# A change to a kernel

A Trainium2 kernel in raw Bass. Each change is traced through the code before it is run; then its result is given, and at the end why.

## The inputs

From the reference program:

~~~python
D_MODEL = 1024
BATCH = 1
SEQ = 512
DEPTH = 1
CHUNK = 64
N_META = 16
BLOCK = math.gcd(N_META, CHUNK)
N_MIXERS = 2
N_LAYERS_A = (DEPTH + N_MIXERS - 1) // N_MIXERS
N_LAYERS_B = DEPTH // N_MIXERS
EPS = 1e-6
D_FF = 2816
A_HEADS = 8
A_DK = D_MODEL // 2 // A_HEADS
A_DV = D_MODEL // A_HEADS
A_CONV = 4
A_QK = A_HEADS * A_DK
A_V = A_HEADS * A_DV
A_COLS = 2 * A_QK + 2 * A_V + 2 * A_HEADS
B_HEADS = 8
B_DK = 128
B_DV = D_MODEL // B_HEADS
B_F = B_HEADS * B_DK
B_I = B_HEADS * B_DV
B_COLS = 2 * B_F + 2 * B_I
MLA_HEADS = 8
Q_LORA_RANK = 256
KV_LORA_RANK = 128
QK_NOPE_DIM = 64
QK_ROPE_DIM = 32
V_HEAD_DIM = 64
MLA_SCALE = (QK_NOPE_DIM + QK_ROPE_DIM) ** -0.5
Q_BLOCK = 128
RET_HEADS = 8
RET_HEAD_DIM = 64
RET_CHUNK = 128
D_MIX = MLA_HEADS * V_HEAD_DIM + RET_HEADS * RET_HEAD_DIM
ROPE_THETA = 10000.0
D_IN = sum(IN_SIZES)
SPLIT_POINTS = tuple(int(s) for s in np.cumsum(IN_SIZES)[:-1])
_drawn_inputs = setup_inputs
def setup_inputs(seed=0):
    out = dict(first_inputs(seed))
    for name, value in second_inputs(seed + 1).items():
        if name != "x":
            out[name + "_2"] = value
    return out
def setup_inputs(seed=0):
    import zlib
    import numpy as np
    out = dict(_drawn_inputs(seed))
    spreads = {}
    factors = {'a_conv_b': 3.867,
     'ffn1_norm_2': 8.0,
     'mix_norm_2': 5.395,
     'q_norm_2': 8.0,
     'kv_norm_2': 8.0,
     'ffn2_norm_2': 23.261}
    for name, (base, spread) in spreads.items():
        noise = np.random.default_rng([zlib.crc32(name.encode()), seed]).standard_normal(out[name].shape)
        drawn = base * np.exp(spread * noise) if base else spread * noise
        out[name] = __import__('jax').numpy.asarray(drawn.astype(out[name].dtype))
    for name, factor in factors.items():
        out[name] = (out[name] * factor).astype(out[name].dtype)
    return out
~~~

## The kernel

This version passes the check below. Parts that the changes do not touch are left out, as marked.

~~~python
from contextlib import ExitStack
import numpy as np
import concourse.bass as bass
from concourse import mybir
F32 = mybir.dt.float32
F32R = mybir.dt.float32r
I32 = mybir.dt.int32
ACT = mybir.ActivationFunctionType
ALU = mybir.AluOpType
AX_X = mybir.AxisListType.X
P = 128
D = 1024
KD = D // P
META = 16
SEQ = 512
TOK = META + SEQ
HALF = TOK // 2
DFF = 2816
KF = DFF // P
EPS = 1e-6
CH = SEQ // P
HEADS = 8
A_DK = 64
# ... lines 24 to 29 stand in the diff
RET_DIM = 64
RET = HEADS * RET_DIM
ROPE_THETA = 10000.0
WIN = SEQ + SEQ - P
SLOTS = 4
UNIT = 1024
STARTED = 1
AHEAD = SLOTS - 1
# ... lines 38 to 48 left out
for _name, _cols in [("ident", P), ("ones", P), ("tri", P), ("selcol", HEADS * HEADS),
                     ("perm", P), ("permpe", QK_DIM), ("block", P), ("invf", 2), ("relpos", WIN), ("relneg", WIN)]:
    CONST[_name] = slice(_n, _n + _cols)
    _n += _cols
NCONST = _n
def constants():
# ... lines 55 to 67 left out
    for b in range(P // RET_DIM):
        rows = slice(b * RET_DIM, (b + 1) * RET_DIM)
# ... lines 70 to 78 left out
def program(nc, dram, out, stop=99):
    ctx = ExitStack()
    def sb(name, shape, dt=F32):
        return ctx.enter_context(nc.sbuf_tensor(name, shape, dt))
    def region(tensors):
        with ExitStack() as r:
            return {n: r.enter_context(nc.sbuf_tensor(n, s, dt)) for n, s, dt in tensors}
# ... lines 86 to 89 left out
    def sems(stage, names):
        return {n: ctx.enter_context(nc.semaphore(f"{stage}_{n}")) for n in names}
    hT = sb("hT", [P, KD * TOK])
    raw = sb("raw", [P, SLOTS, UNIT])
    whi = sb("whi", [P, SLOTS, UNIT], F32R)
    wlo = sb("wlo", [P, SLOTS, UNIT], F32R)
    wa = sb("wa", [P, 2 * TOK])
    wb = sb("wb", [P, 2 * TOK])
    sq = sb("sq", [P, 2 * TOK])
    acc = sb("acc", [P, TOK])
    rbc = sb("rbc", [P, TOK])
# ... lines 101 to 128 left out
    m1r = region([(n + "_r", shape, F32R) for n, shape, _ in m1_all])
# ... lines 130 to 142 left out
    ps = ctx.enter_context(nc.psum_tensor("ps", [P, 8, 512], F32))
    def cols(n):
        return (0, TOK) if n == TOK else (META, SEQ)
    def tile(buf, k, n, start=0):
        o, w = cols(n)
        ap = buf[:, bass.ds(k * TOK + o, w)]
        return ap.rearrange("p (a n) -> p a n", a=2) if n == TOK else ap
    def bank(b, n, rows=P):
        return ps[0:rows, b:b + 2, 0:HALF] if n == TOK else ps[0:rows, b, :]
    def pieces(b, n):
        if n == TOK:
            return [(ps[:, b + c, 0:HALF], HALF * c, HALF) for c in range(2)]
        return [(ps[:, b, :], META, SEQ)]
    def gain(name, k):
        return vec[:, VEC[name] + k:VEC[name] + k + 1]
    def kcols(w, c0, n, k0=0, kn=KD):
        return w[k0 * P:(k0 + kn) * P, c0:c0 + n].rearrange("(k p) n -> p k n", p=P)
    FFN_PIECES = [(0, 8), (8, 8), (16, KF - 16)]
    NU_UP, NU_DOWN = 2 * KF, KD * len(FFN_PIECES)
    NU_FFN = NU_UP + NU_DOWN
    w1, w2 = dram["a_w_in"][0], dram["w_in_2"][0]
# ... lines 164 to 170 stand in the diff
    c_kv, c_kpe = Q_RANK, Q_RANK + KV_RANK
    c_rq = c_kpe + ROPE_DIM
    c_rk, c_rv, c_rg = c_rq + RET, c_rq + 2 * RET, c_rq + 3 * RET
    units2 = [kcols(w2, m * P, P) for m in range(2)] + [kcols(w2, c_kv, P), kcols(w2, c_kpe, ROPE_DIM)]
    units2 += [kcols(w2, c + m * P, P) for c in (c_rq, c_rk) for m in range(4)]
    units2 += [kcols(w2, c_rv, 512, 2 * j, 2) for j in range(4)]
    units2 += [kcols(w2, c_rg + m * P, P) for m in range(4)]
    units2 += [kcols(dram["w_uq_2"][0], 384 * j, 384, 0, 2) for j in range(2)]
    units2 += [kcols(dram["w_ukv_2"][0], 0, 1024, 0, 1)]
    units2 += [kcols(dram["w_o_2"][0], m * P, P) for m in range(8)]
    f_in, f_out = dram["ffn_w_in"][0], dram["ffn_w_out"][0]
    FFNS = [
# ... lines 183 to 189 left out
    U_M1 = NU_FFN
    FFNS[0]["u0"] = 0
    FFNS[1]["u0"] = U_M1 + len(units1)
# ... lines 193 to 196 left out
    assert UNITS % SLOTS == 0
    raw_loaded = [ctx.enter_context(nc.semaphore(f"raw_loaded{s}")) for s in range(SLOTS)]
    hi_done, lo_done, unit_done = (ctx.enter_context(nc.semaphore(n)) for n in ("hi_done", "lo_done", "unit_done"))
    def slot_view(buf, u, a, n):
        return buf[:, u % SLOTS, 0:a * n].rearrange("p (a n) -> p a n", a=a)
    init = sems("init", ["x0", "x1", "x2", "x3", "meta", "ident", "gains", "vecs", "const", "turned", "h_ready", "eps"])
    NORM = ["sq_ready", "summed", "hi_ready", "x_ready"]
    OUTP = ["v_ready", "sq_ready", "acc_done"]
    norm_s, out_s = sems("norm", NORM), sems("out", OUTP)
    res_s = sems("res", ["t_ready", "h_ready"])
    ffn_s = sems("ffn", ["gate_scaled", "silu_done", "banks_free", "product", "hi_ready", "hid_ready"])
    r_s = sems("rms", ["sums", "root", "recip", "spread", "ready"])
    norm_at = [dict(sq_ready=KD * i, summed=i, hi_ready=KD * i, x_ready=KD * i) for i in range(6)]
    out_at = [dict(v_ready=(KD + 2) * i, sq_ready=KD * i, acc_done=(KD + 2) * i) for i in range(6)]
    res_at = [dict(t_ready=KD * i, h_ready=KD * i) for i in range(3)]
    ffn_at = [dict(gate_scaled=KF * i, silu_done=KF * i, banks_free=(KF + 2) * i, product=KF * i, hi_ready=KF * i,
                   hid_ready=(KF + 2) * i) for i in range(4)]
    N0, R0, N1, R1, N2, R2, N3, N4, N5, N6 = range(10)
# ... lines 215 to 221 stand in the diff
    a2 = sems("mix2", ["const", "pos", "decay", "raw_ready", "swapped", "swap_used", "roped", "angle", "trig",
                       "csq", "cstat", "croot", "cnorm", "chi", "csplit", "rg_ready", "rv_ready", "lg1", "lg2", "lg_ready",
                       "arg", "dec_ready", "dots", "RS_ready", "o_done", "ob_ready", "mean", "cent", "csq2",
                       "var", "rroot", "r_ready", "r_hi", "r_split", "dec_used"])
    a3 = sems("mla", ["q_part", "cosine", "q_raw", "swapped", "q_ready", "k_part", "k_ready", "kpe_ready", "v_part",
                      "v_ready", "dots", "max_ready", "P_exp", "P_ready", "turned", "PT_act", "PT_dve",
                      "o_done", "o_hi", "o_split"])
    fin_s = sems("fin", ["t_ready", "turned", "kept_act", "stored"])
    steps = {e: ctx.enter_context(nc.semaphore(f"{e}_step")) for e in ("dve", "act")}
    step_count = {"dve": 0, "act": 0}
    def link(e, name, ins):
        step_count[name] += 1
        ins.then_inc(steps[name], 1)
        e.wait_ge(steps[name], step_count[name])
    def load_ffn(sp, f):
        u0 = f["u0"]
        first = 0
        if u0 == 0:
            for j in range(SLOTS):
                src = kcols(f["gate"] if j % 2 == 0 else f["up"], (f["gc"] if j % 2 == 0 else f["uc"]) + (j // 2) * P, P)
                sp.dma_start(slot_view(raw, j, KD, P), src).then_inc(raw_loaded[j], 16)
            first = 1
        with sp.Fori(first, KF // 2) as i:
            for j in range(4):
                u = u0 + j
                sp.wait_ge(lo_done, 4 * i + (u - SLOTS + 1))
                w, c = (f["gate"], f["gc"]) if j % 2 == 0 else (f["up"], f["uc"])
                src = w.rearrange("(k p) n -> p k n", p=P)[:, :, bass.ds(i * (2 * P) + (c + (j // 2) * P), P)]
                sp.dma_start(slot_view(raw, u, KD, P), src).then_inc(raw_loaded[u % SLOTS], 16)
        u0 += NU_UP
        with sp.Fori(0, 2) as i:
            for j in range(4):
                for q, (k0, kn) in enumerate(FFN_PIECES):
                    u = u0 + 3 * j + q
                    sp.wait_ge(lo_done, 12 * i + (u - SLOTS + 1))
                    src = f["down"][k0 * P:(k0 + kn) * P, :].rearrange("(k p) n -> p k n", p=P)
                    sp.dma_start(slot_view(raw, u, kn, P), src[:, :, bass.ds(i * (4 * P) + j * P, P)]) \
                      .then_inc(raw_loaded[u % SLOTS], 16)
    def load_units(sp, u0, units):
# ... lines 261 to 266 stand in the diff
            sp.dma_start(x_tok[:, c, :], dram["x"][0, c * P:(c + 1) * P, :]).then_inc(init[f"x{c}"], 16)
        load_ffn(sp, FFNS[0])
        load_units(sp, U_M1, units1)
        load_ffn(sp, FFNS[1])
        load_ffn(sp, FFNS[2])
        load_units(sp, U_M2, units2)
        load_ffn(sp, FFNS[3])
        for c in range(CH):
            sp.wait_ge(fin_s["kept_act"], 2 * (c + 1))
            sp.dma_start(out[0, c * P:(c + 1) * P, :], fin["otok"][:, c, :]).then_inc(fin_s["stored"], 16)
        sp.wait_ge(fin_s["stored"], 16 * CH)
    def pool_lo(pool, u0, u1):
        def lo(u, r=0):
            pool.wait_ge(hi_done, SLOTS * r + (u + 1))
            pool.tensor_tensor(wlo[:, u % SLOTS, :], raw[:, u % SLOTS, :], whi[:, u % SLOTS, :].bitcast(F32),
                               ALU.subtract).then_inc(lo_done, 1)
        whole = (u1 - u0) // SLOTS
        if whole > 0:
            with pool.Fori(0, whole) as r:
                for j in range(SLOTS):
                    lo(u0 + j, r)
# ... lines 288 to 294 stand in the diff
        for h in range(HEADS):
            for q, (j, w) in enumerate(S_PARTS):
                e = e_tile(h, j, None, w)
                pool.wait_ge(a1["S_hi"], 3 * h + q + 1)
                pool.tensor_tensor(e_tile(h, j, m1r["E_r"], w), e, e_tile(h, j, Shi, w).bitcast(F32), ALU.subtract) \
                    .then_inc(a1["S_split"], 1)
# ... lines 301 to 304 left out
    def pool_rope(pool):
        rows = slice(NOPE, QK_DIM)
# ... lines 307 to 312 left out
    def prog_gpsimd(pool):
        u = 0
        for i, (start, n) in enumerate(((U_M1, TOK), (FFNS[1]["u0"], SEQ), (FFNS[2]["u0"], SEQ))):
            if i == 1:
                pool_lo(pool, u, U_M1 + 25 + AHEAD)
                u = U_M1 + 25 + AHEAD
# ... lines 319 to 329 left out
        pool_lo(pool, U_M2 + 20 + AHEAD, UNITS)
    cursor = [0]
    def split_hi(act, u, reg=None, stride=0):
        s = u % SLOTS
        if reg is None:
# ... lines 335 to 340 stand in the diff
            act.wait_ge(raw_loaded[s], reg * (16 * stride // SLOTS) + 16 * (u // SLOTS + 1))
            act.wait_ge(unit_done, STARTED + reg * stride + (u - SLOTS + 1))
        act.activation(whi[:, s, :], raw[:, s, :], ACT.Copy).then_inc(hi_done, 1)
    def split_to(act, last):
        while cursor[0] <= min(last + AHEAD, UNITS - 1):
            split_hi(act, cursor[0])
            cursor[0] += 1
    def act_root(act, i):
        at, n = r_at[i], R_TOK.get(i, SEQ)
        c0 = 0 if n == TOK else 1
        act.wait_ge(r_s["sums"], at["sums"] + 1)
        act.activation(rcol[:, c0:], ps[:, 7, c0:CH + 1], ACT.Sqrt, scale=1.0 / D, bias=eps[:, :]) \
           .then_inc(r_s["root"], 1)
# ... lines 354 to 359 stand in the diff
    def act_norm(act, i, n, source, offset, squares, name, g0):
        s, at = norm_s, norm_at[i]
        for k in range(KD):
            act.wait_ge(source, offset + k + 1)
            act.activation(tile(xhi, k, n), tile(hT, k, n), ACT.Copy, scale=gain(name, g0 + k)) \
               .then_inc(s["hi_ready"], 1)
            if squares:
                act.activation(tile(sqbuf, k, n), tile(hT, k, n), ACT.Square).then_inc(s["sq_ready"], 1)
    def act_ffn(act, i):
        f, s, at = FFNS[i], ffn_s, ffn_at[i]
        n, u0 = f["n"], f["u0"]
        def gated(r, b):
            act.wait_ge(s["gate_scaled"], at["gate_scaled"] + r * 2 + (b + 1))
            act.activation(tile(wa, b, n), tile(wa, b, n), ACT.Silu).then_inc(s["silu_done"], 1)
            act.wait_ge(s["product"], at["product"] + r * 2 + (b + 1))
# ... lines 375 to 380 left out
                for e in (2 * b + AHEAD, 2 * b + AHEAD + 1):
                    split_hi(act, u0 + e, r, 4)
                gated(r, b)
        cursor[0] += NU_UP - 4
    def act_out(act, i, n, add, u0, per):
# ... lines 386 to 392 stand in the diff
            else:
                act.wait_ge(unit_done, STARTED + d * per + (u0 + per * (j + 1)))
                value = out_bank(i, j % 4, n)
            act.activation(tile(sq, j % 2, n), value, ACT.Square).then_inc(s["sq_ready"], 1)
        if u0 + 8 * per >= UNITS:
# ... lines 398 to 407 left out
    def act_mlstm(act):
        s, u0 = a1, U_M1
        for m in range(8):
            split_to(act, u0 + m)
            if m >= 1:
                act.wait_ge(s["conv_done"], m)
                act.activation(m1["qkT"][:, (m - 1) * TOK:m * TOK], cacc((m - 1) % 2), ACT.Silu) \
                   .then_inc(s["qk_ready"], 1)
        act.wait_ge(s["conv_done"], 8)
        act.activation(m1["qkT"][:, 7 * TOK:8 * TOK], cacc(1), ACT.Silu).then_inc(s["qk_ready"], 1)
        split_to(act, u0 + 8)
        act.wait_ge(s["neg_abs"], 1)
        link(act, "act", act.activation(gc, gc, ACT.Exp))
        act.activation(gc, gc, ACT.Ln, bias=ones[0:HEADS, 0:1]).then_inc(s["softplus"], 1)
        for n in range(2):
            split_to(act, u0 + 9 + 4 * n + 3)
            act.wait_ge(unit_done, STARTED + u0 + 9 + 4 * n + 4)
            for c in V_ORDER:
                hi, _, bank_, r = v_part(n, c)
                act.activation(hi, bank_, ACT.Copy, scale=r).then_inc(s["v_ready"], 1)
# ... lines 428 to 433 left out
        act.wait_ge(s["const"], 32)
        act.activation(m1r["selcol_r"][:, :], m1["selcol"][:, :], ACT.Copy).then_inc(s["qk_hi"], 1)
        act.wait_ge(unit_done, STARTED + u0 + 25)
# ... lines 437 to 460 left out
    def act_mix2(act):
        s, u0 = a2, U_M2
# ... lines 463 to 465 left out
        for e in range(12):
            split_to(act, u0 + e)
            if e == 1:
                for k in range(2):
                    act.wait_ge(s["raw_ready"], k + 1)
                    act.activation(sq[:, k * TOK:k * TOK + SEQ], m2["cq"][:, k, :], ACT.Square).then_inc(s["csq"], 1)
            if e == 2:
                act.wait_ge(s["raw_ready"], 3)
                act.wait_ge(s["cstat"], 1)
                act.activation(sq[:, 0:SEQ], m2["ckv"][:, :], ACT.Square).then_inc(s["csq"], 1)
# ... lines 476 to 493 left out
        act.wait_ge(unit_done, STARTED + u0 + 16)
# ... lines 495 to 514 left out
        for h in range(2, HEADS + 1):
            m = h // 2 - 1
            if h % 2 == 0:
                act.wait_ge(s["o_done"], m + 1)
                act.activation(tile(wa, m % 2, SEQ), ps[:, m % 2, :], ACT.Copy).then_inc(s["ob_ready"], 1)
            if h + 1 < HEADS:
                decays(h + 1)
            if h % 2 == 0:
                act.wait_ge(s["cent"], m + 1)
                act.activation(tile(sq, m % 2, SEQ), tile(wa, m % 2, SEQ), ACT.Square).then_inc(s["csq2"], 1)
# ... lines 525 to 527 left out
    def act_deviation(act, m):
        act.wait_ge(a2["var"], m + 1)
        link(act, "act", act.activation(rbc[:, 0:SEQ], ps[:, 7, :], ACT.Ln, bias=eps[:, :]))
        act.activation(rbc[:, 0:SEQ], rbc[:, 0:SEQ], ACT.Exp, scale=-0.5).then_inc(a2["rroot"], 1)
    def act_ret_hi(act, m):
        act.wait_ge(a2["r_ready"], m + 1)
        act.activation(tile(xhi, 4 + m, SEQ), tile(wa, m % 2, SEQ), ACT.Copy).then_inc(a2["r_hi"], 1)
    def act_mla(act):
        s, u0 = a3, U_M2 + 20
        act.wait_ge(a2["dec_used"], CH * HEADS)
        for h in range(HEADS):
# ... lines 539 to 543 left out
            if h % 4 == 3:
                act.wait_ge(unit_done, STARTED + u0 + h // 4 + 1)
# ... lines 546 to 551 left out
        for c in range(CH):
            if c < CH - 1:
                act.wait_ge(s["v_part"], c + 1)
            else:
                act.wait_ge(unit_done, STARTED + u0 + 3)
            act.activation(m3["vm"][:, c, :], ps[:, 6 + c % 2, :], ACT.Copy).then_inc(s["v_ready"], 1)
# ... lines 558 to 588 left out
    def prog_scalar(act):
        act.dma_start(ident[:, :], dram["const"][:, CONST["ident"]]).then_inc(init["ident"], 16)
# ... lines 591 to 595 left out
        for name, n in VEC_ROWS:
            src = rows[name] if name in rows else dram[name].rearrange("a (k p) -> (a k) p", p=P)
            act.dma_start(vrows[VEC[name]:VEC[name] + n, :], src).then_inc(init["gains" if name == "norm_gains" else "vecs"], 16)
            if name == "norm_gains":
                act.dma_start(meta_tok[:, :], dram["meta_tokens"]).then_inc(init["meta"], 16)
        act.dma_start(ones[:, :], dram["const"][:, CONST["ones"]]).then_inc(init["const"], 16)
        act.dma_start(gateb[:, :], dram["a_gate_b"].rearrange("a (t h) -> h (a t)", t=2),
                      allow_slow_non_contiguous=True).then_inc(init["const"], 16)
# ... lines 604 to 613 left out
        for name in ("tri", "selcol"):
            act.dma_start(m1[name][:, :], dram["const"][:, CONST[name]]).then_inc(a1["const"], 16)
# ... lines 616 to 632 left out
        for name in ("permpe", "perm", "block", "invf", "relpos", "relneg"):
            act.dma_start(m2[name][:, :], dram["const"][:, CONST[name]]).then_inc(a2["const"], 16)
# ... lines 635 to 642 left out
        act_norm(act, 5, SEQ, out_s["v_ready"], out_at[4]["v_ready"] + 2, False, "ffn2_norm_2", 0)
# ... lines 644 to 648 left out
        act.wait_ge(r_s["recip"], r_at[N6]["recip"] + 1)
# ... lines 650 to 664 left out
    S_PART_OF = [1, 2, 3, 3, 3]
    def v_part(n, c):
        rows, j = (META, 0) if c < 0 else (P, c + 1)
        hi, lo = ((m1["vm_hi"], m1["vm_lo"]) if c < 0 else (m1["v_hi"][:, c], m1["v_lo"][:, c]))
        half = slice(n * 512, (n + 1) * 512)
        return hi[:, half], lo[:, half], ps[0:rows, V_BANK[n][c], :], rcol[0:rows, j:j + 1]
# ... lines 671 to 677 stand in the diff
        c0 = 0 if n == TOK else 1
        v.wait_ge(s["root"], at["root"] + 1)
        v.reciprocal(rcol[:, c0:], rcol[:, c0:]).then_inc(s["recip"], 1)
    def r_ready(v, i):
        v.wait_ge(r_s["ready"], r_at[i]["ready"] + (2 if i in R_TOK else 1))
    def lo_of_x(v, i, k, n, name, g0):
        v.wait_ge(norm_s["hi_ready"], norm_at[i]["hi_ready"] + k + 1)
        v.scalar_tensor_tensor(out=tile(xlo, k, n), in0=tile(hT, k, n), scalar=gain(name, g0 + k),
                               in1=tile(xhi, k, n).bitcast(F32), op0=ALU.mult, op1=ALU.subtract) \
         .then_inc(norm_s["x_ready"], 1)
    def sum_square(v, i, k, n):
        def add(a, b, *needs):
# ... lines 690 to 692 left out
            return v.tensor_tensor(tile(sqbuf, a, n), tile(sqbuf, a, n), tile(sqbuf, b, n), ALU.add) \
                    .then_inc(steps["dve"], 1)
        if k % 2 == 1:
            v.wait_ge(norm_s["sq_ready"], norm_at[i]["sq_ready"] + k + 1)
            add(k - 1, k)
        if k % 4 == 3:
            add(k - 3, k - 1, step_count["dve"])
# ... lines 700 to 707 left out
    def dve_ffn(v, i, rms):
        f, s, at, n, u0 = FFNS[i], ffn_s, ffn_at[i], FFNS[i]["n"], FFNS[i]["u0"]
        r_ready(v, rms)
        with v.Fori(0, KF // 2) as r:
            for b in range(2):
                v.wait_ge(unit_done, STARTED + r * 4 + (u0 + 2 * b + 1))
                v.wait_ge(s["banks_free"], at["banks_free"] + r * 2 + (b + 1))
                v.tensor_tensor(tile(wa, b, n), bank(2 * b if n == TOK else b, n), tile(rbc, 0, n), ALU.mult) \
                 .then_inc(s["gate_scaled"], 1)
                v.wait_ge(s["silu_done"], at["silu_done"] + r * 2 + (b + 1))
                v.wait_ge(unit_done, STARTED + r * 4 + (u0 + 2 * b + 2))
                v.wait_ge(s["hid_ready"], at["hid_ready"] + r * 2 + (b + 1))
                v.tensor_tensor(tile(wb, b, n), tile(wa, b, n), bank(4 + 2 * b if n == TOK else 2 + b, n), ALU.mult) \
                 .then_inc(s["banks_free"], 1)
                v.wait_ge(s["banks_free"], at["banks_free"] + r * 2 + (b + 3))
                v.tensor_tensor(tile(wb, b, n), tile(wb, b, n), tile(rbc, 0, n), ALU.mult).then_inc(s["product"], 1)
                v.wait_ge(s["hi_ready"], at["hi_ready"] + r * 2 + (b + 1))
                v.tensor_tensor(tile(hid_lo, r * 2 + b, n), tile(wb, b, n),
                                tile(hid_hi, r * 2 + b, n).bitcast(F32), ALU.subtract).then_inc(s["hid_ready"], 1)
    def free_ffn(v):
# ... lines 728 to 734 stand in the diff
        with v.Fori(0, 2) as r:
            for j in range(4):
                if add is not None:
                    v.wait_ge(unit_done, STARTED + r * (4 * per) + (u0 + per * (j + 1)))
# ... lines 739 to 757 stand in the diff
                v.tensor_tensor(tile(wa, k % 2, n), tile(value, k, n), tile(rbc, 0, n), ALU.mult).then_inc(s["t_ready"], 1)
            if k >= 2:
                lo_of_x(v, norm, k - 2, n, name, g0)
    def dve_mlstm(v):
        s, u0 = a1, U_M1
        v.wait_ge(norm_s["x_ready"], norm_at[1]["x_ready"] + KD)
        v.memset(zpad(0)[:, 0:3], 0.0)
        v.memset(zpad(1)[:, 0:3], 0.0)
        v.memset(go, 1.0).then_inc(s["pad"], 1)
        v.wait_ge(s["pad"], 1)
        r_ready(v, N1)
        for m in range(8):
            b = m % 2
            v.wait_ge(unit_done, STARTED + u0 + m + 1)
            if m >= 2:
                v.wait_ge(s["conv_done"], m - 1)
            v.tensor_tensor(zpad(b)[:, 3:3 + TOK].rearrange("p (a n) -> p a n", a=2), bank(2 * (m % 3), TOK),
                            tile(rbc, 0, TOK), ALU.mult).then_inc(s["z_ready"], 1)
            v.wait_ge(s["z_ready"], m + 1)
            if m >= 2:
                v.wait_ge(s["qk_ready"], m - 1)
            w = [gain("a_conv_w", 8 * j + m) for j in range(CONV)]
            link(v, "dve", v.tensor_scalar(cacc(b), zpad(b)[:, 3:3 + TOK], w[3], gain("a_conv_b", m), ALU.mult, ALU.add))
            for j in (2, 1):
                link(v, "dve", v.scalar_tensor_tensor(out=cacc(b), in0=zpad(b)[:, j:j + TOK], scalar=w[j], in1=cacc(b),
                                                      op0=ALU.mult, op1=ALU.add))
            v.scalar_tensor_tensor(out=cacc(b), in0=zpad(b)[:, 0:TOK], scalar=w[0], in1=cacc(b), op0=ALU.mult,
# ... lines 785 to 793 stand in the diff
        v.scalar_tensor_tensor(out=gc, in0=gb, scalar=-1.0, in1=gb, op0=ALU.mult, op1=ALU.min).then_inc(s["neg_abs"], 1)
        v.wait_ge(s["softplus"], 1)
        link(v, "dve", v.scalar_tensor_tensor(out=gb, in0=gb, scalar=0.0, in1=gc, op0=ALU.min, op1=ALU.subtract))
        link(v, "dve", v.tensor_tensor_scan(gc, go, gb, 0.0, ALU.mult, ALU.add))
        link(v, "dve", v.tensor_tensor(ga, ga, gc, ALU.subtract))
        link(v, "dve", v.tensor_tensor_scan(gb, ga, ga, 0.0, ALU.max, ALU.max))
        link(v, "dve", v.tensor_tensor(gc, gc, gb, ALU.add))
# ... lines 801 to 803 left out
        for n in range(2):
            for q, c in enumerate(V_ORDER):
                hi, lo, bank_, r = v_part(n, c)
                v.wait_ge(s["v_ready"], 5 * n + q + 1)
# ... lines 808 to 810 left out
        link(v, "dve", v.tensor_copy(m1["acol"][0:META, 0:HEADS], ps[0:META, 3, 0:HEADS]))
        v.tensor_copy(m1["acol"][:, HEADS:], ps[:, 3, HEADS:(CH + 1) * HEADS]).then_inc(s["acol_ready"], 1)
        v.tensor_copy(m1["mcol"][:, :], ps[:, 3, (CH + 1) * HEADS:(2 * CH + 1) * HEADS]).then_inc(s["acol_ready"], 1)
        for m in range(8):
            v.wait_ge(unit_done, STARTED + u0 + 17 + m + 1)
            v.tensor_tensor(tile(m1["y"], m, SEQ), ps[:, 1 + m % 2, :], rbc[:, META:TOK], ALU.mult).then_inc(s["og_raw"], 1)
# ... lines 817 to 827 left out
        v.wait_ge(a1["const"], 32)
# ... lines 829 to 871 left out
    def dve_normed(v, m):
        ob = tile(wa, m % 2, SEQ)
        v.wait_ge(a2["rroot"], m + 1)
        v.tensor_tensor(ob, ob, rbc[:, 0:SEQ], ALU.mult).then_inc(a2["r_ready"], 1)
# ... lines 876 to 881 left out
    def dve_mix2(v):
        s, u0 = a2, U_M2
# ... lines 884 to 887 left out
        v.wait_ge(s["const"], 96)
# ... lines 889 to 908 left out
        def rope(r):
# ... lines 910 to 919 left out
            v.tensor_tensor(x, x, tmp, ALU.add).then_inc(s["roped"], 1)
# ... lines 921 to 924 left out
        def leave(e):
            rows = ROPE_DIM if e == 3 else P
            v.wait_ge(unit_done, STARTED + u0 + at_unit[e] + 1)
            dst = raws[at_unit[e]]
            v.scalar_tensor_tensor(out=dst, in0=ps[0:rows, mix_bank(e), :], scalar=RET_DIM ** -0.5 if 8 <= e < 12 else 1.0,
                                   in1=rbc[0:rows, META:TOK], op0=ALU.mult, op1=ALU.mult).then_inc(s["raw_ready"], 1)
        def latents(step):
            if step == 0:
                v.wait_ge(s["croot"], 2)
                for k in range(3):
                    x = latent(k)[0]
                    r0 = 0 if k < 2 else TOK
                    v.scalar_tensor_tensor(out=x, in0=x, scalar=gain("q_norm_2", k) if k < 2 else gain("kv_norm_2", 0),
                                           in1=wb[:, r0:r0 + SEQ], op0=ALU.mult, op1=ALU.mult).then_inc(s["cnorm"], 1)
# ... lines 939 to 964 left out
        def gate(m):
# ... lines 966 to 968 left out
            link(v, "dve", v.tensor_tensor(ob, ob, m2["rg"][:, m, :], ALU.mult))
# ... lines 970 to 973 left out
        after = {}
# ... lines 975 to 993 left out
    def dve_mla(v):
        s, u0 = a3, U_M2 + 20
        rows = slice(NOPE, QK_DIM)
        for h in range(HEADS):
# ... lines 998 to 1001 left out
            link(v, "dve", v.tensor_tensor(tmp, m3["sinm"][rows, :], ps[rows, 2 + h % 2, :], ALU.mult))
            v.wait_ge(s["cosine"], h + 1)
            v.tensor_tensor(x, x, tmp, ALU.add).then_inc(s["q_ready"], 1)
            v.tensor_copy(m3["kT"][rows, h, :], m3["kpe"][rows, :]).then_inc(s["kpe_ready"], 1)
            if h == 1:
# ... lines 1007 to 1012 stand in the diff
            link(v, "dve", v.reduce_max(small[:, 24 + c:25 + c], ps[:, c % 2, :], AX_X))
            if h >= 1:
                v.wait_ge(s["P_exp"], g - CH + 1)
            v.tensor_scalar(small[:, c:c + 1], small[:, 24 + c:25 + c], -MLA_SCALE, None, ALU.mult) \
             .then_inc(s["max_ready"], 1)
        def scale(h, c):
            v.wait_ge(s["P_exp"], CH * h + c + 1)
            link(v, "dve", v.reciprocal(small[:, 16 + c:17 + c], small[:, 8 + c:9 + c]))
# ... lines 1021 to 1052 left out
    def prog_vector(v):
# ... lines 1054 to 1056 left out
        v.tensor_copy(vec[:, 0:NGAINS], ps[:, 5, 0:NGAINS]).then_inc(init["h_ready"], 1)
        hv = hT[:, :].rearrange("p (k t) -> p k t", k=KD)
        v.wait_ge(init["turned"], 2)
        link(v, "dve", v.tensor_copy(hv[:, :, 0:META], ps[:, 4, 0:KD * META].rearrange("p (k t) -> p k t", k=KD)))
        for k in range(KD):
            v.wait_ge(init["turned"], 3 + k)
            v.tensor_copy(hv[:, k, META:TOK], ps[:, k % 4, :]).then_inc(init["h_ready"], 1)
        v.wait_ge(init["turned"], KD + 3)
        v.tensor_copy(vec[:, NGAINS:], ps[:, 5, NGAINS:NVEC]).then_inc(init["h_ready"], 1)
# ... lines 1066 to 1068 left out
        free_out(v, 0, TOK)
        dve_ffn(v, 0, N0)
        dve_out(v, 0, TOK, ybuf, NU_UP, 3, gains=(8, 0.5))
# ... lines 1072 to 1077 left out
        dve_out(v, 1, SEQ, m1["y"], U_M1 + 25, 1, gains=(24, 1.0))
        dve_rms(v, R1)
        free_ffn(v)
        dve_res(v, 1, SEQ, m1["y"], R1, 2, "norm_gains", 32)
# ... lines 1082 to 1084 left out
        free_out(v, 2, SEQ)
        dve_ffn(v, 1, N2)
        dve_out(v, 2, SEQ, ybuf, FFNS[1]["u0"] + NU_UP, 3, gains=(40, 0.5))
        dve_rms(v, R2)
        free_ffn(v)
        dve_res(v, 2, SEQ, ybuf, R2, 3, "ffn1_norm_2", 0)
        for k in range(1, KD):
            sum_square(v, 3, k, SEQ)
        dve_rms(v, N3)
        free_out(v, 3, SEQ)
        dve_ffn(v, 2, N3)
        dve_out(v, 3, SEQ, hT, FFNS[2]["u0"] + NU_UP, 3, add=0.5)
# ... lines 1097 to 1103 stand in the diff
        dve_norm(v, 5, SEQ, "ffn2_norm_2", 0)
        dve_rms(v, N5)
        free_out(v, 5, SEQ)
        dve_ffn(v, 3, N5)
        dve_out(v, 5, SEQ, hT, FFNS[3]["u0"] + NU_UP, 3, add=0.5)
        for k in range(KD):
            v.tensor_scalar(fin["fin"][:, k, :], tile(hT, k, SEQ), gain("final_norm_2", k), None, ALU.mult) \
             .then_inc(fin_s["t_ready"], 1)
        dve_rms(v, N6)
    NORM_OF_FFN = [0, 2, 3, 5]
    def out_bank(i, j, n):
        return bank(2 * (j % 2) if n == TOK else j % 2 + (0 if i == 1 else 4), n)
    def product(pe, outs, lhs, rhs, first, last):
        n = 0
        for l, r in ((0, 0), (0, 1), (1, 0)):
            for o, x in zip(outs, rhs):
                ins = pe.matmul(o, lhs[l], x[r], start=first and n == 0, stop=last and n == 2)
            n += 1
        return ins
    def w_tile(u, k, n=P, c0=0, width=P):
        return [w[:, u % SLOTS, k * n + c0:k * n + c0 + width] for w in (whi, wlo)]
    def x_cols(k, o, w):
        return [x[:, k * TOK + o:k * TOK + o + w] for x in (xhi, xlo)]
    def project(pe, b, n, u, norm=None, width=P, wn=P):
        for k in range(KD):
            if norm is not None:
                pe.wait_ge(norm_s["x_ready"], norm_at[norm]["x_ready"] + k + 1)
            p = pieces(b, n)
            ins = product(pe, [o[0:width] for o, _, _ in p], w_tile(u, k, wn, 0, width), [x_cols(k, o, w) for _, o, w in p],
                          k == 0, k == KD - 1)
        return ins
    def column_sums(pe, sources, n):
        chunks = ([(0, 0)] if n == TOK else []) + [(c + 1, META + c * P) for c in range(CH)]
        for c, o in chunks:
            for q, (buf, o0) in enumerate(sources):
                ins = pe.matmul(ps[:, 7, c:c + 1], buf[:, o0 + o:o0 + o + P], ones[:, 0:1], start=q == 0,
                                stop=q == len(sources) - 1, skip_group_check=True)
# ... lines 1141 to 1147 stand in the diff
    def first_tiles(pe, norm, n, banks, units):
        for k in range(KD):
            pe.wait_ge(norm_s["x_ready"], norm_at[norm]["x_ready"] + k + 1)
            for b, u in zip(banks, units):
                if k == 0:
                    pe.wait_ge(lo_done, u + 1)
                p = pieces(b, n)
                ins = product(pe, [o for o, _, _ in p], w_tile(u, k), [x_cols(k, o, w) for _, o, w in p], k == 0, k == KD - 1)
                if k == KD - 1:
                    ins.then_inc(unit_done, 1)
    def spread(pe, rms):
        pe.wait_ge(r_s["recip"], r_at[rms]["recip"] + 1)
        if rms in R_TOK:
# ... lines 1161 to 1163 left out
        ins.then_inc(r_s["spread"], 1)
    def pe_ffn(pe, i, norm, rms, acc_of=None):
        f, s, at, n, u0 = FFNS[i], ffn_s, ffn_at[i], FFNS[i]["n"], FFNS[i]["u0"]
        def unit(r, b, g, between=None):
            u = u0 + 2 * b + g
            pe.wait_ge(lo_done, r * 4 + (u + 1))
            pe.wait_ge(s["banks_free"], at["banks_free"] + r * 2 + (b + 1))
            p = pieces((4 * g + 2 * b) if n == TOK else (2 * g + b), n)
            for k in range(KD):
                if between is not None:
                    between(k)
                ins = product(pe, [o for o, _, _ in p], w_tile(u, k), [x_cols(k, o, w) for _, o, w in p],
                              k == 0, k == KD - 1)
            ins.then_inc(unit_done, 1)
        def operand(k):
            pe.wait_ge(norm_s["x_ready"], norm_at[norm]["x_ready"] + k + 1)
        def sums(k):
            if k == (1 if n == TOK else KD - 2):
                sum_norm(pe, norm, n)
            if n == TOK and k == KD - 3:
                spread(pe, rms)
        def spreading(k):
            if n == SEQ and k == 1:
                spread(pe, rms)
# ... lines 1188 to 1192 left out
        else:
            pe.wait_ge(s["banks_free"], at["banks_free"] + 1)
            first_tiles(pe, norm, n, (0, 4) if n == TOK else (0, 2), (u0, u0 + 1))
            unit(0, 1, 0, sums)
        if n == TOK:
            pe.wait_ge(r_s["ready"], r_at[rms]["ready"] + 2)
# ... lines 1199 to 1203 left out
        if n == TOK:
            pe.wait_ge(s["gate_scaled"], at["gate_scaled"] + KF)
        u0 += NU_UP
        v_at = out_at[[0, 2, 3, 5][i]]["v_ready"]
        with pe.Fori(0, 2) as r:
            for j in range(4):
                pe.wait_ge(out_s["v_ready"], v_at + r * 4 + (j + 1))
                b = 2 * (j % 2) if n == TOK else 4 + j % 2
                p = pieces(b, n)
                for q, (k0, kn) in enumerate(FFN_PIECES):
                    u = u0 + 3 * j + q
                    pe.wait_ge(lo_done, r * 12 + (u + 1))
                    for k in range(k0, k0 + kn):
                        if j == 0:
                            pe.wait_ge(s["hid_ready"], at["hid_ready"] + k + 3)
                        ins = product(pe, [o for o, _, _ in p], w_tile(u, k - k0),
                                      [[x[:, k * TOK + o:k * TOK + o + w] for x in (hid_hi, hid_lo)] for _, o, w in p],
                                      k == 0, k == KF - 1)
                    ins.then_inc(unit_done, 1)
    def pe_out(pe, i, u0, order, ready):
        s, at = out_s, out_at[i]
        with pe.Fori(0, 2) as r:
            for j in range(4):
                pe.wait_ge(s["v_ready"], at["v_ready"] + r * 4 + (j + 1))
                pe.wait_ge(lo_done, r * 4 + (u0 + j + 1))
                for q, k in enumerate(order):
# ... lines 1230 to 1232 left out
                    ins = product(pe, [ps[:, j % 2 + (0 if i == 1 else 4), :]], w_tile(u0 + j, k), [x_cols(k, META, SEQ)], q == 0, q == KD - 1)
                ins.then_inc(unit_done, 1)
    def pe_mlstm(pe):
        s, u0 = a1, U_M1
        first_tiles(pe, 1, TOK, (0, 2), (u0, u0 + 1))
        for m in range(2, 8):
            pe.wait_ge(lo_done, u0 + m + 1)
            if m == 3:
                spread(pe, N1)
            if m >= 3:
                pe.wait_ge(s["z_ready"], m - 2)
            project(pe, 2 * (m % 3), TOK, u0 + m, None).then_inc(unit_done, 1)
            if m == 2:
# ... lines 1246 to 1267 stand in the diff
                        x = x_cols(k, 0 if c < 0 else META + P * c, rows)
                        ins = product(pe, [ps[0:rows, V_BANK[n][c], :]], x, [w_tile(u, kk, 512, 0, 512)], k == 0, k == KD - 1)
                ins.then_inc(unit_done, 1)
        pe.wait_ge(s["v_split"], 5)
        pe.wait_ge(s["nm_ready"], 1)
        pe.transpose(ps[0:META, 3, 0:HEADS], ga[:, 0:META], ident[0:HEADS, 0:HEADS])
# ... lines 1274 to 1279 left out
        for m in range(8):
# ... lines 1281 to 1283 left out
            project(pe, 1 + m % 2, SEQ, u0 + 17 + m, None).then_inc(unit_done, 1)
# ... lines 1285 to 1289 left out
        def dots(h, j):
            rows = slice(64 * (h % 2), 64 * (h % 2) + 64)
# ... lines 1292 to 1295 left out
            product(pe, [ps[0:kw, QK_BANK[j], 0:EW[j]]], [x[rows, ks:ks + kw] for x in (xhi, xlo)],
                    [[x[rows, q0:q0 + EW[j]] for x in (xhi, xlo)]], True, True).then_inc(s["dots"], 1)
        pe.wait_ge(s["qk_ready"], 8)
        pe.wait_ge(s["const"], 32)
# ... lines 1300 to 1344 left out
    def pe_mix2(pe):
        s, u0 = a2, U_M2
        def swap(r):
# ... lines 1348 to 1350 left out
            if r == 0:
                pe.wait_ge(s["const"], 96)
# ... lines 1353 to 1357 left out
        for e in range(12):
# ... lines 1359 to 1366 left out
            ins.then_inc(unit_done, 1)
# ... lines 1368 to 1374 left out
            if e == 3:
                pe.wait_ge(s["csq"], 3)
                pe.matmul(ps[:, 3, :], ones[:, :], sq[:, 0:SEQ], start=True, stop=True).then_inc(s["cstat"], 1)
# ... lines 1378 to 1380 left out
        for j in range(4):
# ... lines 1382 to 1387 left out
            ins.then_inc(unit_done, 1)
            if j == 0:
                swap(8)
        for m in range(4):
            pe.wait_ge(lo_done, u0 + 16 + m + 1)
            pe.wait_ge(s["raw_ready"], 11 + m)
            project(pe, m % 2, SEQ, u0 + 16 + m, None).then_inc(unit_done, 1)
# ... lines 1395 to 1419 left out
    def pe_mean(pe, m):
        pe.wait_ge(a2["ob_ready"], m + 1)
        pe.matmul(ps[:, 6, :], m2["block"][:, :], tile(wa, m % 2, SEQ), start=True, stop=True).then_inc(a2["mean"], 1)
    def pe_variance(pe, m):
        pe.wait_ge(a2["csq2"], m + 1)
        pe.matmul(ps[:, 7, :], m2["block"][:, :], tile(sq, m % 2, SEQ), start=True, stop=True).then_inc(a2["var"], 1)
    def pe_mla(pe):
        s, u0 = a3, U_M2 + 20
# ... lines 1428 to 1435 left out
        for h in range(HEADS):
# ... lines 1437 to 1444 left out
            ins.then_inc(unit_done if hh == 3 else s["q_part"], 1)
# ... lines 1446 to 1461 left out
        for c in range(CH):
            if c >= 2:
                pe.wait_ge(s["v_ready"], c - 1)
            o = ps[:, 6 + c % 2, :].rearrange("p (h c) -> p h c", h=HEADS)
            product(pe, [o], [x[:, c * P:(c + 1) * P] for x in lat], [wv], True, True) \
                .then_inc(s["v_part"] if c < CH - 1 else unit_done, 1)
# ... lines 1468 to 1484 left out
        pe.wait_ge(s["v_ready"], CH)
# ... lines 1486 to 1504 left out
    def prog_tensor(pe):
# ... lines 1506 to 1508 left out
        pe.transpose(ps[0:16, 6, 0:16], ident[0:16, 0:16], ident[0:16, 0:16]).then_inc(unit_done, STARTED)
# ... lines 1510 to 1516 left out
        for k in range(KD):
            if k >= 4:
                pe.wait_ge(init["h_ready"], k - 2)
# ... lines 1520 to 1524 left out
        pe.wait_ge(init["const"], 32)
# ... lines 1526 to 1528 left out
        pe.wait_ge(r_s["ready"], r_at[R0]["ready"] + 2)
# ... lines 1530 to 1533 left out
        pe.wait_ge(r_s["ready"], r_at[R1]["ready"] + 1)
# ... lines 1535 to 1537 left out
        pe.wait_ge(r_s["ready"], r_at[R2]["ready"] + 1)
# ... lines 1539 to 1546 left out
        for c in range(CH):
            for j in range(2):
# ... lines 1549 to 1551 left out
                for k in range(4):
                    pe.wait_ge(fin_s["t_ready"], 4 * j + k + 1)
                    ins = pe.transpose(ps[:, g % 4, k * P:(k + 1) * P], fin["fin"][:, 4 * j + k, c * P:(c + 1) * P], ident[:, :])
                ins.then_inc(fin_s["turned"], 1)
    with ctx:
        block = ctx.enter_context(nc.Block())
        @block.sync
        def _(sp):
            prog_sync(sp)
        @block.gpsimd
        def _(pool):
            prog_gpsimd(pool)
        @block.scalar
        def _(act):
            prog_scalar(act)
        @block.vector
        def _(v):
            prog_vector(v)
        @block.tensor
        def _(pe):
            prog_tensor(pe)
_UNUSED = {"b_w_in", "b_f_bias", "b_lb_raw", "b_g_norm", "b_w_out"}
def kernel(**inputs):
# ... lines 1575 to 1578 left out
    for name, value in inputs.items():
# ... lines 1580 to 1583 left out
        dram[name] = nc.dram_tensor(f"in_{name}", a.shape, mybir.dt.from_np(a.dtype), kind="ExternalInput").ap()
    arrays["in_const"] = constants()
    dram["const"] = nc.dram_tensor("in_const", (P, NCONST), F32, kind="ExternalInput").ap()
# ... lines 1587 to 1590 left out
~~~

## The check

Each version is built for the chip and then run in the instruction-level simulator with its race detector on. The run must end, and the outputs must be finite and agree with the reference within bounds. A version can fail by a data race, a semaphore race, a deadlock, NaN or inf, wrong values, a read of memory that it has not written, or a refusal by the build. The simulator fills memory that was never written with NaN and refuses most reads of bytes that still belong to an earlier tile. The race detector takes semaphore waits and drains, with what follows from them, as order. Queue order serves between TensorE's matmuls and transposes, except in the row-tile case below; on another engine it does not order a compute instruction's write after an earlier compute instruction's read, whatever the distance. It also counts as data races, when nothing orders them, two engines on one PSUM bank and 32-partition quadrant, reads included; two matmuls from different row tiles of one tiling mode into one bank and quadrant; and two Pool instructions in which different Q7 cores both read or both write the same 16 partitions, the cores being counted from each operand's start partition. A wait on an engine's compute instruction covers its earlier compute instructions. Most reads of SBUF or PSUM bytes last written under another tensor's name are refused, padding included.

## Change 1, to the kernel above

~~~diff
--- before.py
+++ after.py
@@ -24,6 +24,8 @@
 A_QK = HEADS * A_DK
 A_V = D
 CONV = 4
+F_COL = 32
+GATE_N = 2 * F_COL
 Q_RANK, KV_RANK, ROPE_DIM, NOPE, V_DIM = 256, 128, 32, 64, 64
 QK_DIM = NOPE + ROPE_DIM
 MLA_SCALE = QK_DIM ** -0.5
@@ -164,7 +166,7 @@
     VCOL = 2 * A_QK
     OCOL = VCOL + A_V
     GCOL = OCOL + A_V
-    units1 = [kcols(w1, m * P, P) for m in range(8)] + [kcols(w1, GCOL, 2 * HEADS)]
+    units1 = [kcols(w1, m * P, P) for m in range(8)] + ["gates"]
     units1 += [kcols(w1, VCOL + 512 * n, 512, 2 * j, 2) for n in range(2) for j in range(4)]
     units1 += [kcols(w1, OCOL + m * P, P) for m in range(8)]
     units1 += [kcols(dram["a_w_out"][0], m * P, P) for m in range(8)]
@@ -215,7 +217,7 @@
     R_TOK = {N0: TOK, R0: TOK, N1: TOK}
     r_at = [dict(sums=i, root=i, recip=i, spread=i,
                  ready=sum(2 if j in R_TOK else 1 for j in range(i))) for i in range(10)]
-    a1 = sems("mlstm", ["const", "z_ready", "conv_done", "qk_ready", "pad", "gates_read", "neg_abs", "softplus",
+    a1 = sems("mlstm", ["const", "f_loaded", "z_ready", "conv_done", "qk_ready", "pad", "gates_read", "neg_abs", "softplus",
                         "nm_ready", "em_ready", "v_ready", "v_split", "qk_hi", "qk_split", "S_hi", "S_split", "og_raw", "og_ready", "a_turned", "acol_ready", "bc_done",
                         "E_ready", "dots", "S_ready", "num_done", "num_kept", "rden", "d_turned", "rb_done", "y_ready",
                         "y_hi", "y_split"])
@@ -261,6 +263,11 @@
         for j, src in enumerate(units):
             u = u0 + j
             sp.wait_ge(lo_done, u - SLOTS + 1)
+            if src == "gates":
+                dst = slot_view(raw, u, KD, GATE_N)
+                sp.dma_start(dst[:, :, 0:HEADS], kcols(w1, GCOL, HEADS)).then_inc(raw_loaded[u % SLOTS], 16)
+                sp.dma_start(dst[:, :, F_COL:F_COL + HEADS], kcols(w1, GCOL + HEADS, HEADS)).then_inc(a1["f_loaded"], 16)
+                continue
             sp.dma_start(slot_view(raw, u, src.shape[1], src.shape[2]), src).then_inc(raw_loaded[u % SLOTS], 16)
     def prog_sync(sp):
         for c in range(CH):
@@ -288,7 +295,7 @@
         for u in range(u0 + whole * SLOTS, u1):
             lo(u)
     def pool_res(pool, i, n):
-        for k in range(KD):
+        for k in range(1, KD):
             pool.wait_ge(res_s["t_ready"], res_at[i]["t_ready"] + k + 1)
             pool.tensor_tensor(tile(hT, k, n), tile(hT, k, n), tile(wa, k % 2, n), ALU.add).then_inc(res_s["h_ready"], 1)
     def pool_products(pool):
@@ -335,6 +342,8 @@
             if u >= UNITS:
                 return
             act.wait_ge(raw_loaded[s], 16 * (u // SLOTS + 1))
+            if u == U_M1 + 8:
+                act.wait_ge(a1["f_loaded"], 16)
             if u >= SLOTS:
                 act.wait_ge(unit_done, STARTED + u - SLOTS + 1)
         else:
@@ -354,6 +363,8 @@
         if i == N6:
             return
         act.wait_ge(r_s["spread"], at["spread"] + 1)
+        if i in (R1, R2):
+            act.wait_ge(res_s["t_ready"], res_at[1 if i == R1 else 2]["t_ready"] + 1)
         act.activation(rbc[:, META:TOK], ps[:, 6, :], ACT.Copy).then_inc(r_s["ready"], 1)
         if n == TOK:
             act.activation(rbc[:, 0:META], ps[:, 7, 16:16 + META], ACT.Copy).then_inc(r_s["ready"], 1)
@@ -386,7 +397,7 @@
         s, at = out_s, out_at[i]
         split_to(act, u0 - 1)
         def square(d, j):
-            act.wait_ge(s["acc_done"], at["acc_done"] + d + (j + 1))
+            act.wait_ge(s["acc_done"], at["acc_done"] + d + (j + 2))
             if add:
                 act.wait_ge(s["v_ready"], at["v_ready"] + d + (j + 3))
                 value = tile(hT, d + j, n)
@@ -671,7 +682,9 @@
     ga, gb = wa[0:HEADS, 0:TOK], wa[0:HEADS, TOK:2 * TOK]
     gc, go = wb[0:HEADS, 0:TOK], wb[0:HEADS, TOK:2 * TOK]
     V_ORDER = [0, -1, 1, 2, 3]
-    V_BANK = [{0: 0, 1: 1, 2: 2, 3: 3, -1: 4}, {0: 5, 1: 6, 2: 7, 3: 0, -1: 4}]
+    V_BANK = [{0: 4, -1: 5, 1: 1, 2: 2, 3: 3}, {0: 0, 1: 6, 2: 7, 3: 4, -1: 5}]
+    V_TURN = [(0, -1, 1, 2, 3), (0, 1, 2, 3, -1)]
+    V_Z = {0: 6, 1: 7, 2: 8}
     QK_BANK = [4, 5, 6, 7, 2]
     def dve_rms(v, i):
         s, at, n = r_s, r_at[i], R_TOK.get(i, SEQ)
@@ -728,7 +741,8 @@
         v.memset(cell[:, 0:1], 0.0).then_inc(ffn_s["banks_free"], 2)
         v.memset(cell[:, 1:2], 0.0).then_inc(ffn_s["hid_ready"], 2)
     def free_out(v, i, n):
-        v.memset(tile(acc, 0, n), 0.0).then_inc(out_s["acc_done"], 2)
+        v.memset(tile(sq, 1, n), 0.0).then_inc(out_s["acc_done"], 1)
+        v.memset(tile(acc, 0, n), 0.0).then_inc(out_s["acc_done"], 1)
         v.memset(cell[:, 2:3], 0.0).then_inc(out_s["v_ready"], 2)
     def dve_out(v, i, n, value, u0, per, gains=None, add=None):
         s, at = out_s, out_at[i]
@@ -739,19 +753,31 @@
                     v.scalar_tensor_tensor(out=tile(value, r * 4 + j, n), in0=out_bank(i, j, n), scalar=add,
                                            in1=tile(value, r * 4 + j, n), op0=ALU.mult, op1=ALU.add) \
                      .then_inc(s["v_ready"], 1)
-                v.wait_ge(s["sq_ready"], at["sq_ready"] + r * 4 + (j + 1))
+                if at["sq_ready"] + j > 0:
+                    v.wait_ge(s["sq_ready"], at["sq_ready"] + r * 4 + j)
                 v.wait_ge(s["acc_done"], at["acc_done"] + r * 4 + (j + 2))
-                v.tensor_tensor(tile(acc, 0, n), tile(acc, 0, n), tile(sq, j % 2, n), ALU.add) \
+                v.tensor_tensor(tile(acc, 0, n), tile(acc, 0, n), tile(sq, (j + 1) % 2, n), ALU.add) \
                  .then_inc(s["acc_done"], 1)
                 if add is None:
+                    v.wait_ge(s["sq_ready"], at["sq_ready"] + r * 4 + (j + 1))
                     g0, factor = gains
                     g = vec[:, bass.ds(r * 4 + (VEC["norm_gains"] + g0 + j), 1)]
                     v.tensor_scalar(tile(value, r * 4 + j, n), out_bank(i, j, n), g, factor, ALU.mult, ALU.mult) \
                      .then_inc(s["v_ready"], 1)
     def dve_res(v, i, n, value, rms, norm, name, g0):
         s, at = res_s, res_at[i]
-        r_ready(v, rms)
-        for k in range(KD + 2):
+        if n == TOK:
+            r_ready(v, rms)
+            r0 = tile(rbc, 0, n)
+        else:
+            v.wait_ge(r_s["spread"], r_at[rms]["spread"] + 1)
+            r0 = ps[:, 6, :]
+        v.tensor_tensor(tile(wa, 0, n), tile(value, 0, n), r0, ALU.mult).then_inc(s["t_ready"], 1)
+        v.wait_ge(s["t_ready"], at["t_ready"] + 1)
+        v.tensor_tensor(tile(hT, 0, n), tile(hT, 0, n), tile(wa, 0, n), ALU.add).then_inc(s["h_ready"], 1)
+        if n == SEQ:
+            r_ready(v, rms)
+        for k in range(1, KD + 2):
             if k < KD:
                 if k >= 2:
                     v.wait_ge(s["h_ready"], at["h_ready"] + k - 1)
@@ -785,9 +811,10 @@
                                    op1=ALU.add).then_inc(s["conv_done"], 1)
         v.wait_ge(unit_done, STARTED + u0 + 9)
         g2 = [x.rearrange("p (a n) -> p a n", a=2) for x in (ga, gb)]
-        rg2 = tile(rbc, 0, TOK)[0:HEADS]
-        link(v, "dve", v.tensor_tensor(g2[0], bank(4, TOK, HEADS), rg2, ALU.mult))
-        v.tensor_tensor(g2[1], bank(6, TOK, HEADS), rg2, ALU.mult).then_inc(s["gates_read"], 1)
+        rg2 = tile(rbc, 0, TOK)
+        link(v, "dve", v.tensor_tensor(g2[0], bank(6, TOK)[0:HEADS], rg2[0:HEADS], ALU.mult))
+        f_rows = slice(F_COL, F_COL + HEADS)
+        v.tensor_tensor(g2[1], bank(6, TOK)[f_rows], rg2[f_rows], ALU.mult).then_inc(s["gates_read"], 1)
         link(v, "dve", v.tensor_scalar(ga, ga, gateb[:, 0:1], None, ALU.add))
         v.wait_ge(s["gates_read"], 1)
         link(v, "dve", v.tensor_scalar(gb, gb, gateb[:, 1:2], None, ALU.add))
@@ -1007,6 +1034,7 @@
                 dve_normed(v, 3)
             if h == 2:
                 dve_ret_lo(v, 3)
+                free_out(v, 4, SEQ)
         def maximum(h, c):
             g = CH * h + c
             v.wait_ge(s["dots"], g + 1)
@@ -1097,7 +1125,6 @@
         dve_norm(v, 4, SEQ, "mix_norm_2", 0)
         dve_rms(v, N4)
         dve_mix2(v)
-        free_out(v, 4, SEQ)
         dve_mla(v)
         dve_out(v, 4, SEQ, hT, U_M2 + 23, 1, add=1.0)
         free_ffn(v)
@@ -1141,7 +1168,8 @@
         ins.then_inc(r_s["sums"], 1)
     def sum_out(pe, i, n):
         pe.wait_ge(out_s["acc_done"], out_at[i]["acc_done"] + KD + 2)
-        column_sums(pe, [(acc, 0)], n)
+        pe.wait_ge(out_s["sq_ready"], out_at[i]["sq_ready"] + KD)
+        column_sums(pe, [(acc, 0), (sq, (KD - 1) % 2 * TOK)], n)
     def sum_norm(pe, i, n):
         pe.wait_ge(norm_s["summed"], norm_at[i]["summed"] + 1)
         column_sums(pe, [(sqbuf, 0), (sqbuf, 4 * TOK)], n)
@@ -1246,22 +1274,18 @@
                 sum_norm(pe, 1, TOK)
         pe.wait_ge(lo_done, u0 + 9)
         pe.wait_ge(r_s["ready"], r_at[N1]["ready"] + 2)
-        pe.wait_ge(s["z_ready"], 6)
-        for g in range(2):
-            for k in range(KD):
-                p = pieces(4 + 2 * g, TOK)
-                ins = product(pe, [o[0:HEADS] for o, _, _ in p], w_tile(u0 + 8, k, 2 * HEADS, g * HEADS, HEADS),
-                              [x_cols(k, o, w) for _, o, w in p], k == 0, k == KD - 1)
-        ins.then_inc(unit_done, 1)
-        pe.wait_ge(s["z_ready"], 8)
-        pe.wait_ge(s["gates_read"], 1)
+        project(pe, 6, TOK, u0 + 8, width=F_COL + HEADS, wn=GATE_N).then_inc(unit_done, 1)
         for n in range(2):
+            if n == 1:
+                pe.wait_ge(s["gates_read"], 1)
             for j in range(4):
                 u = u0 + 9 + 4 * n + j
                 pe.wait_ge(lo_done, u + 1)
                 for kk in range(2):
                     k = 2 * j + kk
-                    for c in (0, 1, 2, 3, -1):
+                    for c in V_TURN[n]:
+                        if n == 0 and k == 0 and c in V_Z:
+                            pe.wait_ge(s["z_ready"], V_Z[c])
                         if n == 1 and k == 0 and c in (3, -1):
                             pe.wait_ge(s["v_split"], 1 if c == 3 else 2)
                         rows = META if c < 0 else P
~~~

### Trace

1. Hunks in order.
- Constants: `F_COL = 32`, `GATE_N = 64`.
- `units1[8]` becomes `"gates"`, with new semaphore `f_loaded`.
- `load_units` loads that unit with two DMAs into `raw`.
- `pool_res` starts at k=1.
- `split_hi` waits `f_loaded` for unit U_M1+8.
- `act_root` waits `t_ready` for R1 and R2.
- `square` waits `acc_done` one higher.
- `V_BANK`, `V_TURN` and `V_Z` are new or remapped over PSUM banks 0 to 7.
- `free_out` also zeroes `sq` half 1.
- `dve_out` adds the previous square.
- `dve_res` does k=0 itself, from PSUM bank 6 if n is SEQ.
- Gate read moves to banks 6 and 7, rows 0:8 and 32:40.
- `free_out(v, 4, SEQ)` moves into `dve_mla` at h=2.
- `sum_out` waits `sq_ready` and sums `sq` half 1 too.
- `pe_mlstm`: one `project` for the gates, and waits moved into the V loop.

2. Gate load. The slot is free after `sp.wait_ge(lo_done, u - SLOTS + 1)`, which precedes both DMAs. The first gives `raw_loaded` its usual 16, so later counts of that slot stay right. The second gives `f_loaded` 16. Does every reader wait for both? ScalarE reads first; unit U_M1+8 lies outside the FFN, so it goes through `split_to` with `reg` None and reaches the new wait. Pool waits `hi_done`, hence both DMAs. The columns 8:32 and 40:64 of each 64 hold unit U_M1+4's weights, 1024 columns wide, under the same name `raw`: finite and written. Closed by the `f_loaded` wait.

3. Gate matmul. `project(pe, 6, TOK, u0 + 8, width=40, wn=64)` takes `w_tile` columns k*64 to k*64+40, up to 488, and writes rows 0:40 of banks 6 and 7, columns 0:264. Rows 0:8 are the i gates, rows 32:40 the f gates, and rows 8:32 stale products that nobody reads. Is the old tenant of banks 6 and 7 gone? The spread of N1 and the sums were read by ScalarE, and PE waits `ready + 2` just before. Banks 4 and 5 are not touched, so dropping `z_ready` 6 here is harmless.

4. Gate read. The second `tensor_tensor` has a PSUM input and an SBUF input, both starting at partition 32, and writes `gb` at partition 0. Is that legal? By the Trainium skill's VectorE page the compiler's start-partition comparison and the hang condition concern two SBUF inputs, and only one is in SBUF here; a differing output quadrant only makes an instruction held. `rbc` rows 32:40 carry the same broadcast value as the rows the z products use. `gates_read` rises once, on the second read, after the first was linked.

5. V banks, n=0. Tenants: z tile 5 in banks 4,5; z 6 in 0,1; z 7 in 2,3. Turn (0,-1,1,2,3): c=0 to bank 4 after `z_ready` 6; c=-1 to bank 5, covered by the same wait; c=1 to bank 1 after 7; c=2 to bank 2 after 8; c=3 to bank 3, covered. For n=1: bank 0 was freed by 7; banks 6 and 7 come after `gates_read`; c=3 to bank 4 waits `v_split` 1, which `V_ORDER` makes n=0's c=0, in bank 4; c=-1 to bank 5 waits 2, which is c=-1 in bank 5. The mapping agrees.

The later transpose in bank 3 waits `v_split` 5, the fifth being c=3 in bank 3. The `og` products use banks 1 and 2, whose n=0 tenants rank third and fourth. Bank 4's last tenant is now fourth or fifth of n=1; does `dots` wait for it? VectorE finishes the V loop before its `og_raw` copies, which the second `og` use of a bank must follow, though those wait lines are left out. The bank set of n=1 is otherwise unchanged.

Deadlock here? ScalarE has split to U_M1+11 before it waits `neg_abs`; PE's gate unit needs only U_M1+8, so VectorE proceeds.

6. Delayed accumulation. Let t be the output tile. VectorE step t adds `sq[(t+1)%2]`, square t-1, and needs `sq_ready` t. ScalarE square t overwrites square t-2, read by step t-1, which lifts `acc_done` to t+2; ScalarE waits exactly t+2. At t=0: 2, the two memsets. At t=1: 3, so step 0's read of the zeroed half 1 is over. At t=7: 9.

`if at["sq_ready"] + j > 0` is decided in Python, while r is a loop register. For i=0, j=0 the wait vanishes in both trips, and at r=1 step 4 reads square 3. Is that a race? Stage 0 has `gains`, so `add` is None, and trip r=0, j=3 ends with `v.wait_ge(s["sq_ready"], ... + r * 4 + (j + 1))`, value 4. Square 3 is complete. Later stages have at of 8 or more and keep the wait, including those with `add`.

7. `sum_out`: acc holds squares 0 to 6 after `acc_done` 10, and square 7 sits in half 1, offset `(KD - 1) % 2 * TOK`, complete at `sq_ready` 8. Slices at TOK+16+128c match `tile(sq, 1, SEQ)`. PE now reads `sq`; its later writers follow `sums`, then `root`, so ScalarE and VectorE are both behind it.

For add None, VectorE reads the output bank after ScalarE's square of it, so these two do not collide there.

8. Moved `free_out(4)`. Retention's m=3 uses `sq` half 1, read by `pe_variance(3)`. `dve_normed(v, 3)` waits `rroot` 4, set after `var` 4, so the memset at h=2 comes after PE's read. Waiters on stage 4's counts come after MLA. Whether MLA scratch elsewhere uses `sq` is in left-out lines, as is the place of `free_out` for stage 1.

9. `dve_res`, SEQ. VectorE waits `spread` and reads bank 6; ScalarE waits `t_ready` at+1 before reading the same bank, so the two reads are ordered. R1 maps to 1 and R2 to 2, as the calls use. VectorE reaches that product without needing `ready`, so no cycle. Value 0 was written by VectorE itself; PE's spread waits `recip`, a later VectorE instruction, so the `spread` wait covers it.

`h_ready` now has two incrementers. VectorE gives the first; Pool's k=1 needs `t_ready` at+2, from an instruction behind VectorE's add, and a wait covers earlier ones. Order is fixed. k=2 rewrites `wa` half 0 after `h_ready` at+1; k=3 waits at+2, Pool's k=1. Counts total 8 each. The loop from 1 to 9 still calls `lo_of_x` for 0 to 7. Old readers of `hT` tile 0 ended with the norm's `x_ready` and sums.

10. Weighing: no fault was found in printed lines. The riskiest new access is step 4 of stage 0 reading square 3 without its own wait, closed by the `sq_ready` wait at the end of j=3. The remaining doubt is unseen use of `sq` in the mixers. The forecast is a pass.

Verdict before the run: it passes the check (chance of passing: 77 in 100).

### Result

The version failed with a data race.

~~~text
RaceCondition: Single-core race (core 0)
READ(hT) without proper synchronization with prior op WRITE(hT) which is DVE instruction #1063, but this READ is only synchronized with DVE instructions through #1062.
Prior Instruction I-5103 : DVE TensorScalarPtr out=[dt.float32@hT_set:R[DVE_tmp_5101][[4224, 128], [1, 512]]] in=[dt.float32@ps_set+2560:[[4096, 128], [1, 512]], 0.5, dt.float32@hT_set:R[DVE_tmp_5101][[4224, 128], [1, 512]]] op0=AluOpType.mult reverse0=False op1=AluOpType.add reverse1=False apply_transpose=False is_tensor_scalar_addr=False is_scalar_tensor_tensor=True is_tensor_tensor_scan=False negate_second_output=False  update:S[out_v_ready]++1
Current Instruction I-5120 : DVE TensorScalarPtr out=[dt.float32@fin_set+3584:[[4096, 128], [1, 512]]] in=[dt.float32@hT_set+3712:[[4224, 128], [1, 512]], dt.float32@vec_set+79:[[123, 128], [1, 1]]] op0=AluOpType.mult reverse0=False op1=AluOpType.bypass reverse1=False apply_transpose=False is_tensor_scalar_addr=False is_scalar_tensor_tensor=False is_tensor_tensor_scan=False negate_second_output=False  update:S[fin_t_ready]++1
~~~

## Trying a fix

The prior write, DVE #1063, is stage 5's `hT` update from bank 5 (`ps_set+2560`), with factor 0.5 and `out_v_ready`. The current read is the `fin["fin"]` product at `hT_set+3712`, which is 7*528+16: tile 7. Before the change, `dve_out` ended on `sq_ready` at+8; ScalarE's square 7 waits for the `v_ready` of tile 7, so that wait covered the write. The new `if at["sq_ready"] + j > 0:` wait stops at at+7, and the `acc_done` wait at+9 reaches only step 6's add, #1062. Tile 7 therefore has no wait. VectorE needs the count `v_ready` at+k+3 before reading tile k. The final loop is the place, since waiting for square 7 in `dve_out` would undo the delay. Printed `lo_of_x` reads wait for `hi_ready`, and `dve_res` for `spread`, which follows `recip`.

~~~diff
--- before.py
+++ after.py
@@ -1135,4 +1135,5 @@
         dve_out(v, 5, SEQ, hT, FFNS[3]["u0"] + NU_UP, 3, add=0.5)
         for k in range(KD):
+            v.wait_ge(out_s["v_ready"], out_at[5]["v_ready"] + k + 3)
             v.tensor_scalar(fin["fin"][:, k, :], tile(hT, k, SEQ), gain("final_norm_2", k), None, ALU.mult) \
              .then_inc(fin_s["t_ready"], 1)
~~~

`free_out` raises `v_ready` by 2 and each output tile by 1, so tile k is written at at+k+3, and tile 7 at at+10, the stage's total. Every increment comes from an earlier VectorE instruction, so the wait cannot deadlock. The reported read stands near the program's end, which suggests that the earlier stages ran clean. What remains is a hidden fault in the last sums or transposes, or in a left-out use of the scratch; that risk looks small. Chance of passing: 91 in 100.

The patched version passed the check.

The pass confirms that tile 7's read lacked a wait, and that this one supplies it; the patched version was not run on a chip. The patch cures the fault: the waits for tiles 0 to 6 are already covered, and the delayed accumulation stays. The try's "would undo the delay" is too wide: one wait placed after the loop of `dve_out` would give up only the overlap at its end.

## Why change 1 failed

By the check's rule, queue order does not cover a VectorE read after a VectorE write. Before the change, ScalarE's own wait carried that order back.

On a chip, step 7's add and seven `fin` instructions stand between. The Trainium skill's VectorE page says same-engine read-after-write is unsafe, but measured that one intervening operation removes the stale read, so harm is unlikely; not run.

The trace in hindsight. Step 6 fell short by omission. It closed, correctly as far as it goes, with "Later stages have at of 8 or more and keep the wait, including those with `add`". It tested the lowered wait only for `sq`, and assumed that the buffer being read was all the old wait protected. It never quoted ScalarE's `v_ready` wait in `square`.

No step visited the `fin` loop, an unchanged reader in `prog_vector`. Running stage 5's last trip on paper, with the `sq_ready` and `acc_done` waits of its last step beside the loop's reads of `hT`, would have shown the gap. After stages 3 and 4 the next reader of `hT` on VectorE is `dve_norm`, whose body is left out; the printed `lo_of_x` waits `hi_ready`, which ScalarE raises after its own source wait, and the patched version passed with no wait added there.

Step 10 was wrong as a result: the fault lay in printed lines, and neither the access it called riskiest nor the doubt it kept about `sq` in the mixers was the place. The counts of `sq_ready` and `acc_done` in steps 6 and 7 hold.

To carry over. When a wait is lowered or removed, list every write it covered through the other engine's own waits, including the waiting engine's own, and check the last trip's write against the next reader after the loop, even in unchanged code.
